# Transformer trunk with softmax attention, retention and gated feed-forward blocks

A Trainium2 kernel in Tile, and a series of changes to it. Each change is traced through the code, then its result is given.

The kernel runs an attention layer, a feed-forward block, a retention layer and a second feed-forward block over 1024 tokens, and closes with an RMS norm. Weights and activations are split into `F32R` high and low parts; TensorE multiplies them in three matmuls per block, and many projections use seven block products named in `PRODUCTS` instead of eight. ScalarE and VectorE evacuate the PSUM banks (after the attention layer, seven of tag `mm` and one of tag `ms`) into SBUF tiles of tags such as `y` and `b`; other SBUF tiles, such as staged weights and their sums, have tags such as `q`, `st`, `wh` and `wl`, and DMAs spill intermediates to DRAM tiles. Reads and writes of each tile give the dependencies from which waits are derived, and a tile whose tag has no free slot waits for the last access to an earlier tile of that tag.

## The inputs

The reference program's inputs, by name, type and shape:

~~~text
x: float32 [1, 1024, 1024]
norm_mix: float32 [2, 1024]
norm_ffn: float32 [2, 1024]
fox_w_in: float32 [1, 1024, 3080]
fox_b_f: float32 [1, 8]
fox_w_out: float32 [1, 1024, 1024]
ret_w_in: float32 [1, 1024, 6144]
ret_w_out: float32 [1, 2048, 1024]
ffn_w_in: float32 [2, 1024, 5632]
ffn_w_out: float32 [2, 2816, 1024]
final_norm: float32 [1024]
~~~

## The kernel

This version passes the check below. Parts that the changes do not touch are left out, as marked.

~~~python
from contextlib import ExitStack
import numpy as np
import concourse.bass as bass
import concourse.bass_isa as bass_isa
import concourse.tile as tile
from concourse import mybir
from concourse._compat import with_exitstack
F32 = mybir.dt.float32
F32R = mybir.dt.float32r
AF = mybir.ActivationFunctionType
ALU = mybir.AluOpType
PSUM = bass.MemoryType.PSUM
DRAM = bass.MemoryType.DRAM
P = 128
S = 1024
D = 1024
KT = D // P
H = 512
TB = S // P
EPS = 1e-6
FOX_HEADS = 8
RET_HEADS = 4
DFF = 2816
FT = DFF // P
CHUNK = 64
VF0 = 256 + FOX_HEADS
@with_exitstack
def trunk(ctx, tc, nc, d, out):
    cp = ctx.enter_context(tc.tile_pool(name="cp", bufs=1))
    yp = ctx.enter_context(tc.tile_pool(name="yp", bufs=16))
    dp = ctx.enter_context(tc.tile_pool(name="dp", bufs=1, space=DRAM))
    def const(name, shape):
        t = cp.tile(shape, F32, tag=name, name=name)
        nc.sync.dma_start(t, d[name])
        return t
    ones = cp.tile([P, P], F32, tag="ones", name="ones")
    nc.gpsimd.memset(ones, 1.0)
    zero = cp.tile([P, P], F32, tag="zero", name="zero")
    nc.scalar.activation(zero, ones, AF.Copy, scale=0.0)
    gains = cp.tile([P, 5, KT], F32, tag="gains", name="gains")
    nc.scalar.dma_start(gains, d["gains"])
    R = cp.tile([P, S], F32, tag="R", name="R")
    cnt = [0]
    def nm(s):
        cnt[0] += 1
        return f"{s}_{cnt[0]}"
    def small(shape, tag, bufs=2):
        return cp.tile(shape, F32, tag=tag, name=nm(tag), bufs=bufs)
    def wload(src, width=512):
        st = wp.tile([P, 512 + 16], F32, tag="st", name=nm("st"), bufs=2)[:, :width]
        nc.sync.dma_start(st, src)
        hi = wp.tile([P, 512 + 16], F32R, tag="wh", name=nm("wh"))[:, :width]
        lo = wp.tile([P, 512 + 16], F32R, tag="wl", name=nm("wl"))[:, :width]
        nc.scalar.copy(hi, st)
        nc.vector.tensor_tensor(lo, st, hi.bitcast(F32), op=ALU.subtract)
        return hi, lo
    def wtile(src, nk):
        parts = []
        for k in range(0, nk, 4):
            n = min(4, nk - k)
            hi, lo = wload(src[:, k * P:(k + n) * P], n * P)
            parts += [(hi[:, j * P:(j + 1) * P], lo[:, j * P:(j + 1) * P]) for j in range(n)]
        return parts
    def split(hi, lo, src):
        nc.scalar.copy(hi, src)
        nc.vector.tensor_tensor(lo, src, hi.bitcast(F32), op=ALU.subtract)
    def xtile():
        return (ap_.tile([P, S], F32R, tag="xh", name=nm("xh")),
                ap_.tile([P, S], F32R, tag="xl", name=nm("xl")))
    def mm3(ps, wts, acts, cols, first=True, last=True):
        n = len(wts)
        for k in range(n):
            wh, wl = wts[k]
            xh, xl = acts[k]
            nc.tensor.matmul(ps, wh, xh[:, cols], start=(first and k == 0), stop=False)
            nc.tensor.matmul(ps, wh, xl[:, cols], start=False, stop=False)
            nc.tensor.matmul(ps, wl, xh[:, cols], start=False, stop=(last and k == n - 1))
    HALF = (slice(0, H), slice(H, S))
    class Norm:
        def __init__(self, gi, pool, tag, acc_tag, bufs=2):
            self.gi, self.pool, self.tag, self.bufs = gi, pool, tag, bufs
            self.acc = [pool.tile([P, H], F32, tag=acc_tag, name=nm("acc"), bufs=2) for _ in range(2)]
            self.xg = []
            self.n = [0, 0]
        def feed(self, kt, halves, hi_lo=True):
            if hi_lo:
                g = gains[:, self.gi, kt:kt + 1]
                hi, lo = xtile()
                for h in range(2):
                    nc.scalar.activation(hi[:, HALF[h]], halves[h], AF.Copy, scale=g)
                    nc.vector.scalar_tensor_tensor(lo[:, HALF[h]], halves[h], g, hi[:, HALF[h]].bitcast(F32),
                                                   op0=ALU.mult, op1=ALU.subtract)
                self.xg.append((hi, lo))
        def square(self, h, src):
            if self.n[h] == 0:
                nc.scalar.activation(self.acc[h], src, AF.Square)
            else:
                q = self.pool.tile([P, H], F32, tag=self.tag, name=nm("sq"), bufs=self.bufs)
                nc.scalar.activation(q, src, AF.Square)
                nc.vector.tensor_tensor(self.acc[h], self.acc[h], q, op=ALU.add)
            self.n[h] += 1
    def rsqrt(v, n, r2=None):
        sd = small([P, n], "rs_a")
        nc.scalar.activation(sd, v, AF.Sqrt)
        r = small([P, n], "rs_b")
        nc.vector.reciprocal(r, sd)
        t = small([P, n], "rs_c")
        nc.vector.tensor_tensor(t, r, r, op=ALU.mult)
        nc.vector.tensor_tensor(t, t, v, op=ALU.mult)
        nc.vector.tensor_scalar(t, t, -0.5, 1.5, op0=ALU.mult, op1=ALU.add)
        if r2 is None:
            r2 = small([P, n], "rs_d")
        nc.vector.tensor_tensor(r2, r, t, op=ALU.mult)
        return r2
    def colsum(acc, mp, mtag):
        ps = mp.tile([P, H], F32, tag=mtag, name=nm("cs"))
        for b in range(4):
            nc.tensor.matmul(ps[:, b:b + 1], acc[:, b * P:(b + 1) * P], ones[:, 0:1], start=True, stop=True)
        return ps
    def rows(col, mp, mtag):
        ps = mp.tile([P, H], F32, tag=mtag, name=nm("rw"))
        for b in range(4):
            nc.tensor.matmul(ps[:, b * P:(b + 1) * P], col[:, b:b + 1].to_broadcast([P, P]), ident,
                             start=True, stop=True)
        return ps
    def rms(norm, mp, mtag, halves=(0, 1)):
        rc = small([P, TB], "rcol", 2)
        for h in halves:
            ps = colsum(norm.acc[h], mp, mtag)
            v = small([P, 4], "rv")
            nc.vector.tensor_scalar(v, ps[:, 0:4], 1.0 / D, EPS, op0=ALU.mult, op1=ALU.add)
            rsqrt(v, 4, rc[:, 4 * h:4 * h + 4])
        for h in halves:
            ps = rows(rc[:, 4 * h:4 * h + 4], mp, mtag)
            nc.scalar.copy(R[:, HALF[h]], ps)
        return rc
    xd = [dp.tile([P, S], F32, tag=f"xd{k}", name=f"xd{k}") for k in range(KT)]
    xd2 = [dp.tile([P, S], F32, tag=f"xe{k}", name=f"xe{k}") for k in range(KT)]
    with ExitStack() as fs:
        fp = fs.enter_context(tc.tile_pool(name="fox", bufs=2, reuse_waits="tile"))
        ap_ = fs.enter_context(tc.tile_pool(name="xg", bufs=KT, reuse_waits="tile"))
        wp = fs.enter_context(tc.tile_pool(name="wp", bufs=5, reuse_waits="tile"))
        mp = fs.enter_context(tc.tile_pool(name="foxp", bufs=1, space=PSUM, reuse_waits="tile"))
        od = [[dp.tile([P, S], F32, tag=f"od{h}{s}", name=f"od{h}{s}") for s in "hl"] for h in range(FOX_HEADS)]
        def mm_ps():
            return mp.tile([P, H], F32, tag="mm", name=nm("mm"), bufs=3)
        def half(tag, bufs=2):
            if tag in ("t", "x"):
                return yp.tile([P, H], F32, tag="y", name=nm(tag))
            return fp.tile([P, H], F32, tag=tag, name=nm(tag), bufs={"rec": 1, "o": 1}.get(tag, bufs))
# ... lines 151 to 164 left out
        def proj_head(idx, evac):
            w = wk0 if idx == 1 else wtile(d["fox_qk"][idx], KT)
            for h in range(2):
                ps = mm_ps()
                mm3(ps, w, xg, HALF[h])
                evac(h, ps)
        def k_head(h):
            kh = fp.tile([P, S], F32R, tag="kh", name=nm("kh"))
            kl = fp.tile([P, S], F32R, tag="kl", name=nm("kl"))
            proj_head(2 * h + 1, lambda b, ps: split(kh[:, HALF[b]], kl[:, HALF[b]], ps))
            return kh, kl
        def q_head(h):
            qh = fp.tile([P, S], F32R, tag="qh", name=nm("qh"))
            ql = fp.tile([P, S], F32R, tag="ql", name=nm("ql"))
            def evac(b, ps):
                t = half("qf")
                nc.vector.tensor_tensor(t, ps, R[:, HALF[b]], op=ALU.mult)
                split(qh[:, HALF[b]], ql[:, HALF[b]], t)
            proj_head(2 * h, evac)
            return qh, ql
        def v_pair(p, rc):
# ... lines 186 to 193 left out
            for b in range(TB):
# ... lines 195 to 202 left out
                vh = fp.tile([P, 256], F32R, tag="vh", name=nm("vh"), bufs=12)
                vl = fp.tile([P, 256], F32R, tag="vl", name=nm("vl"), bufs=12)
# ... lines 205 to 211 left out
        def decay_bias(z):
# ... lines 213 to 236 left out
            ps = mp.tile([P, H], F32, tag="ms", name=nm("c"))
# ... lines 238 to 254 left out
        def attend(h, kk, qq, vs, dk, rks):
# ... lines 256 to 258 left out
            for qb in range(2):
# ... lines 260 to 262 left out
                for kb in range(nkb):
                    dg = kb - 4 * qb
                    c0 = max(0, min(dg, 2)) * P
                    ps = mp.tile([P, H], F32, tag="st", name=nm("st"), bufs=2)
# ... lines 267 to 287 left out
                M = half("M")
                nc.gpsimd.partition_all_reduce(M, mx, channels=P, reduce_op=bass_isa.ReduceOp.max)
                pv = mp.tile([P, H], F32, tag="pv", name=nm("pv"), bufs=2)
                acc = half("acc")
                for kb, (t, c0) in enumerate(ts):
                    nc.vector.tensor_tensor(t[:, c0:], t[:, c0:], M[:, c0:], op=ALU.subtract)
                    nc.scalar.activation(t[:, c0:], t[:, c0:], AF.Exp)
                    ph = fp.tile([P, H], F32R, tag="ph", name=nm("ph"), bufs=3)
                    pl = fp.tile([P, H], F32R, tag="pl", name=nm("pl"), bufs=3)
# ... lines 297 to 322 left out
                oh = fp.tile([P, H], F32R, tag="ph", name=nm("oh"), bufs=3)
                ol = fp.tile([P, H], F32R, tag="pl", name=nm("ol"), bufs=3)
# ... lines 325 to 327 left out
        def reload(h):
            hi, lo = xtile()
            nc.sync.dma_start(hi.bitcast(F32), od[h][0])
            dma = nc.sync.dma_start(lo.bitcast(F32), od[h][1])
            reloads.append(dma.ins)
            return hi, lo
# ... lines 334 to 341 left out
        bf = cp.tile([P, FOX_HEADS], F32, tag="bf", name="bf")
# ... lines 343 to 359 left out
        for n in range(KT):
            w = wtile(d["fox_o"][n], KT)
            hv = []
            for b in range(2):
                tg, nb = (("mm", 3), ("mm", 3), ("mm", 3), ("st", 2), ("st", 2), ("pv", 2))[(2 * n + b) % 6]
                ps = mp.tile([P, H], F32, tag=tg, name=nm("op"), bufs=nb)
# ... lines 366 to 371 left out
                nc.sync.dma_start(xd[n][:, HALF[b]], x)
                hv.append(x)
            xs.append(hv)
    bp = ctx.enter_context(tc.tile_pool(name="big", bufs=56, reuse_waits="tile"))
    yq = ctx.enter_context(tc.tile_pool(name="yq", bufs=4, reuse_waits="tile"))
    sp = ctx.enter_context(tc.tile_pool(name="sp", bufs=6, reuse_waits="tile"))
    mp = ctx.enter_context(tc.tile_pool(name="mp", bufs=1, space=PSUM, reuse_waits="tile"))
    NB = 7
    def bu(s="b"):
        return bp.tile([P, H], F32R, tag="b", name=nm(s))
    def mm_ps():
        return mp.tile([P, H], F32, tag="mm", name=nm("mm"), bufs=NB)
    def qu(s):
        return yq.tile([P, H], F32, tag="q", name=nm(s))
    def bsplit(src, g=None):
        hi, lo = bu(), bu()
        if g is None:
            split(hi, lo, src)
        else:
            nc.scalar.activation(hi, src, AF.Copy, scale=g)
            nc.vector.scalar_tensor_tensor(lo, src, g, hi.bitcast(F32), op0=ALU.mult, op1=ALU.subtract)
        return hi, lo
    class Combos:
        NAMES = ("B11", "T2", "T1", "T3", "B21", "B22", "T4")
        def __init__(self, gi):
            self.gi = gi
            self.t = {n: [None] * 4 for n in self.NAMES}
            self.rest = []
        def feed(self, j, e, o, fresh=True):
            def gained(k, u):
                t = [qu("xg") if k == 0 else yu("xg") for _ in range(2)] if fresh else u
                for h in range(2):
                    nc.scalar.activation(t[h], u[h], AF.Copy, scale=gains[:, self.gi, k:k + 1])
                return t
            e, o = gained(2 * j, e), gained(2 * j + 1, o)
            t1 = sp.tile([P, H], F32, tag="sc", name=nm("t1"), bufs=4)
            t2 = sp.tile([P, H], F32, tag="sc", name=nm("t2"), bufs=4)
            self.t["B11"][j] = bsplit(e[0])
            nc.vector.tensor_tensor(t1, e[1], e[0], op=ALU.subtract)
            nc.vector.tensor_tensor(t2, o[1], t1, op=ALU.subtract)
            self.t["T2"][j] = bsplit(t2)
            self.t["T1"][j] = bsplit(t1)
            nc.vector.tensor_tensor(e[1], o[1], e[1], op=ALU.subtract)
            nc.vector.tensor_tensor(e[0], o[0], t2, op=ALU.subtract)
            self.rest.append({"B21": o[0], "T3": e[1], "B22": o[1], "T4": e[0]})
        def finish(self):
            for n in self.NAMES[3:]:
                for j in range(4):
                    self.t[n][j] = bsplit(self.rest[j][n])
        def get(self, n):
            return self.t[n]
    class Stored:
        def __init__(self, name):
            self.d = {n: dp.tile([P, 4 * H], F32, tag=name + n, name=name + n) for n in Combos.NAMES}
            self.t = {}
        def put(self, j, e, o):
            t1, t2, t4 = qu("t1"), qu("t2"), qu("t4")
            nc.vector.tensor_tensor(t1, e[1], e[0], op=ALU.subtract)
            nc.vector.tensor_tensor(t2, o[1], t1, op=ALU.subtract)
            nc.vector.tensor_tensor(e[1], o[1], e[1], op=ALU.subtract)
            nc.vector.tensor_tensor(t4, o[0], t2, op=ALU.subtract)
            for n, t in zip(Combos.NAMES, (e[0], t2, t1, e[1], o[0], o[1], t4)):
                nc.sync.dma_start(self.d[n][:, j * H:(j + 1) * H], t)
        def get(self, n):
            if n not in self.t:
                self.t[n] = []
                for i in range(2):
                    st = sp.tile([P, 1024], F32, tag="st", name=nm("st"), bufs=5)
                    nc.sync.dma_start(st, self.d[n][:, i * 1024:(i + 1) * 1024])
                    self.t[n] += [bsplit(st[:, HALF[j]]) for j in range(2)]
            return self.t[n]
    def wsplit(src):
        hi = sp.tile([P, 512], F32R, tag="wh", name=nm("wh"))
        lo = sp.tile([P, 512], F32R, tag="wl", name=nm("wl"))
        split(hi, lo, src)
        return hi, lo
    class Blocks:
        def __init__(self, src):
            self.s1, self.ready = None, {}
            sts = []
            for i in range(2):
                st = sp.tile([P, 1024], F32, tag="st", name=nm("st"), bufs=5)
                nc.sync.dma_start(st, src[:, i * 1024:(i + 1) * 1024])
                sts.append(st)
            self.a11, self.a12 = sts[0][:, 0:512], sts[0][:, 512:1024]
            self.a21, self.a22 = sts[1][:, 0:512], sts[1][:, 512:1024]
        def sums(self, early=False):
            if early:
                self.s1, self.s2 = qu("s1"), qu("s2")
            else:
                self.s1 = sp.tile([P, 512], F32, tag="sc", name=nm("s1"), bufs=4)
                self.s2 = sp.tile([P, 512], F32, tag="sc", name=nm("s2"), bufs=4)
            nc.vector.tensor_tensor(self.s1, self.a21, self.a22, op=ALU.add)
            nc.vector.tensor_tensor(self.s2, self.s1, self.a11, op=ALU.subtract)
        def early(self):
            self.ready["A11"] = wsplit(self.a11)
            self.sums(True)
            self.ready["S2"] = wsplit(self.s2)
        def get(self, n):
            if n in self.ready:
                return self.ready[n]
            if n == "A11":
                return wsplit(self.a11)
            if n == "S2":
                return wsplit(self.s2)
            if n == "S1":
                return wsplit(self.s1)
            if n == "S3":
                nc.vector.tensor_tensor(self.a21, self.a11, self.a21, op=ALU.subtract)
                return wsplit(self.a21)
            if n == "A12":
                return wsplit(self.a12)
            if n == "S4":
                nc.vector.tensor_tensor(self.s2, self.a12, self.s2, op=ALU.subtract)
                return wsplit(self.s2)
            return wsplit(self.a22)
    PRODUCTS = (("A11", "B11", "a"), ("S2", "T2", "b"), ("S1", "T1", "c"), ("S3", "T3", "b"),
                ("A12", "B21", "a"), ("S4", "B22", "c"), ("A22", "T4", "b"))
    def yu(s):
        return yp.tile([P, H], F32, tag="y", name=nm(s))
    class Products:
        def __init__(self, src, X):
            self.w, self.X, self.banks = src if isinstance(src, Blocks) else Blocks(src), X, {}
        def __call__(self, i):
            n, t, bk = PRODUCTS[i]
            if n == "S2" and not self.w.s1:
                self.w.sums()
            hi, lo = self.w.get(n)
            tt = self.X.get(t)
            new = bk not in self.banks
            if new:
                self.banks[bk] = mm_ps()
            ps = self.banks[bk]
            for j in range(4):
                js = slice(j * P, (j + 1) * P)
                th, tl = tt[j]
                f = new and j == 0
                nc.tensor.matmul(ps, hi[:, js], th, start=f, stop=False, skip_group_check=not new)
                nc.tensor.matmul(ps, hi[:, js], tl, start=False, stop=False, skip_group_check=not new)
                nc.tensor.matmul(ps, lo[:, js], th, start=False, stop=(j == 3), skip_group_check=not new)
    def pair_acc(src, X, y, first):
        prod = Products(src, X)
        banks = prod.banks
        if first:
            y.update({n: yu(n) for n in ("11", "12", "21", "22")}, p=qu("p"))
        def add(n, bk):
            nc.vector.tensor_tensor(y[n], banks[bk], y[n], op=ALU.add)
        def put(n, bk):
            nc.scalar.copy(y[n], banks[bk]) if first else add(n, bk)
# ... lines 521 to 534 left out
    def paired_out(wsrc, stored, scale_rows, xold):
        ys = [{} for _ in range(4)]
        out = [[None, None] for _ in range(KT)]
        for g, X in enumerate(stored):
            for n in range(4):
# ... lines 540 to 545 left out
                for i in range(2):
                    for h in range(2):
# ... lines 548 to 550 left out
                        xo = sp.tile([P, H], F32, tag="xo", name=nm("xo"), bufs=2)
# ... lines 552 to 554 left out
        return out
    def pair_T(src, X):
        prod = Products(src, X)
        banks = prod.banks
        prod(0)
        p1 = yu("p1")
        nc.scalar.copy(p1, banks["a"])
        prod(1)
        u2 = yu("u2")
        nc.vector.tensor_tensor(u2, banks["b"], p1, op=ALU.add)
        prod(2)
        prod(3)
        u3 = yu("u3")
        nc.vector.tensor_tensor(u3, banks["b"], p1, op=ALU.add)
        c22 = yu("c22")
        nc.vector.tensor_tensor(c22, banks["c"], u3, op=ALU.add)
        prod(4)
        prod(5)
        nc.vector.tensor_tensor(u2, banks["c"], u2, op=ALU.add)
        prod(6)
        nc.vector.tensor_tensor(p1, banks["b"], p1, op=ALU.add)
        return banks["a"], u2, p1, c22, u3
    def pair_N(srcs, X):
# ... lines 578 to 610 left out
        for s in range(2):
            nc.vector.tensor_tensor(u3[s], banks["b"][s], p1[s], op=ALU.add)
            nc.vector.tensor_tensor(c22[s], banks["c"][s], u3[s], op=ALU.add)
        prod(*PRODUCTS[4])
        prod(*PRODUCTS[5])
        for s in range(2):
            nc.vector.tensor_tensor(u2[s], banks["c"][s], u2[s], op=ALU.add)
        prod(*PRODUCTS[6])
        for s in range(2):
            nc.vector.tensor_tensor(p1[s], banks["b"][s], p1[s], op=ALU.add)
            nc.scalar.copy(u3[s], banks["a"][s])
        return u3, u2, p1, c22
    def wtile2(src, nk):
        parts = []
        for k in range(0, nk, 4):
            n = min(4, nk - k)
            st = sp.tile([P, 1024], F32, tag="st", name=nm("st"), bufs=5)
            nc.sync.dma_start(st[:, :n * P], src[:, k * P:(k + n) * P])
            hi = sp.tile([P, 512], F32R, tag="wh", name=nm("wh"))
            lo = sp.tile([P, 512], F32R, tag="wl", name=nm("wl"))
            split(hi[:, :n * P], lo[:, :n * P], st[:, :n * P])
            parts += [(hi[:, j * P:(j + 1) * P], lo[:, j * P:(j + 1) * P]) for j in range(n)]
        return parts
    def mm_u(ps, wts, acts, h):
        n = len(wts)
        for k in range(n):
            wh, wl = wts[k]
            xh, xl = acts[k][h]
            nc.tensor.matmul(ps, wh, xh, start=(k == 0), stop=False)
            nc.tensor.matmul(ps, wh, xl, start=False, stop=False)
            nc.tensor.matmul(ps, wl, xh, start=False, stop=(k == n - 1))
    def load_units(src, gate=None):
        r = []
        st = sp.tile([P, 1024], F32, tag="st", name=nm("st"), bufs=5)
        nc.sync.dma_start(st, src)
        if gate is not None:
            gt = sp.tile([P, 1024], F32, tag="st", name=nm("st"), bufs=5)
            nc.sync.dma_start(gt, gate)
            nc.vector.tensor_tensor(st, st, gt, op=ALU.mult)
        for h in range(2):
            r.append(bsplit(st[:, HALF[h]]))
        return r
    def out_proj(wsrc, y, acts, xnew, gi, nextw):
        norm = Norm(gi, sp, "sc", "sacc", 4)
        X = Combos(gi)
        for n in range(KT):
            if n == KT - 2:
                nw = Blocks(nextw)
                nw.early()
            w = wtile2(wsrc[n, :, -len(acts) * P:], len(acts))
            for h in range(2):
                ps = mm_ps()
                mm_u(ps, w, acts, h)
                u = y[n][h]
                nc.vector.tensor_tensor(u, ps, u, op=ALU.add)
                norm.square(h, u)
                nc.sync.dma_start(xnew[n][:, HALF[h]], u)
            if n % 2:
                X.feed(n // 2, y[n - 1], y[n])
        X.finish()
        return X, norm, nw
    def ffn(i, X, nrm, xold, xnew, last, nw):
        ad = [dp.tile([P, S], F32, tag=f"ad{i}_{f}", name=f"ad{i}_{f}") for f in range(16, FT)]
        stored = [Stored(f"ac{i}_{g}_") for g in range(2)]
        for f in range(FT):
            c11, c12, c21, c22, t = pair_T(nw if f == 0 and nw else d["ffn_in"][i, f], X)
            if f == 0:
                rms(nrm, mp, "ms")
            nc.vector.tensor_tensor(t, c11, R[:, HALF[0]], op=ALU.mult)
            nc.scalar.activation(t, t, AF.Silu)
            nc.vector.tensor_tensor(c12, c12, R[:, HALF[1]], op=ALU.mult)
            nc.scalar.activation(c12, c12, AF.Silu)
            nc.vector.tensor_tensor(c21, c21, t, op=ALU.mult)
            nc.vector.tensor_tensor(c22, c22, c12, op=ALU.mult)
            if f < 16:
                if f % 2 == 0:
                    even = (c21, c22)
                else:
                    stored[f // 8].put(f % 8 // 2, even, (c21, c22))
                continue
            nc.vector.tensor_tensor(c21, c21, R[:, HALF[0]], op=ALU.mult)
            nc.vector.tensor_tensor(c22, c22, R[:, HALF[1]], op=ALU.mult)
            nc.sync.dma_start(ad[f - 16][:, HALF[0]], c21)
            nc.sync.dma_start(ad[f - 16][:, HALF[1]], c22)
        y = paired_out(d["ffn_out_pairs"][i], stored, True, xold)
        wsrc = d["ffn_out"][i]
        acts = [load_units(t) for t in ad]
        if not last:
            return out_proj(wsrc, y, acts, xnew, 2, d["ret_qk"][1])
        norm = Norm(4, sp, "sc", "sacc", 4)
        ws = []
        for n in range(KT):
            w = []
            for k in (0, 4):
                wid = min(4, len(ad) - k) * P
                st = sp.tile([P, 1024], F32, tag="st", name=nm("st"), bufs=5)[:, :wid]
                nc.sync.dma_start(st, wsrc[n, :, k * P:k * P + wid])
                hi, lo = bu()[:, :wid], bu()[:, :wid]
                split(hi, lo, st)
                w += [(hi[:, j * P:(j + 1) * P], lo[:, j * P:(j + 1) * P]) for j in range(wid // P)]
            ws.append(w)
        for h in range(2):
            for n in range(KT):
                u = y[n][h]
                ps = mm_ps()
                mm_u(ps, ws[n], acts, h)
                nc.vector.tensor_tensor(u, ps, u, op=ALU.add)
                norm.square(h, u)
            rms(norm, mp, "ms", (h,))
            for n in range(KT):
                u = y[n][h]
                nc.vector.scalar_tensor_tensor(u, u, gains[:, 4, n:n + 1], R[:, HALF[h]],
                                               op0=ALU.mult, op1=ALU.mult)
                nc.sync.dma_start(out[:, n, HALF[h]], u)
        return None
    X = Combos(1)
    for j in range(4):
        X.feed(j, xs[2 * j], xs[2 * j + 1], False)
    X.finish()
    X, nrm, nw = ffn(0, X, norm, xd, xd2, False, None)
    qd = [[dp.tile([P, S], F32, tag=f"qd{k}", name=f"qd{k}") for k in range(2 * h, 2 * h + 2)] for h in range(RET_HEADS)]
    kd = [[dp.tile([P, S], F32, tag=f"kd{k}", name=f"kd{k}") for k in range(2 * h, 2 * h + 2)] for h in range(RET_HEADS)]
    vd = [dp.tile([P, 2 * D], F32, tag=f"vd{k}", name=f"vd{k}") for k in range(TB)]
    gd = [dp.tile([P, S], F32, tag=f"gd{k}", name=f"gd{k}") for k in range(16)]
    zd = [dp.tile([P, S], F32, tag=f"zd{k}", name=f"zd{k}") for k in range(16)]
    gpn = const("ret_gpn", [P, 2, RET_HEADS, TB])
    cos, sin = [qu("cos") for _ in range(2)], [qu("sin") for _ in range(2)]
    for h in range(2):
        nc.sync.dma_start(cos[h], d["ret_cos"][:, HALF[h]])
        nc.sync.dma_start(sin[h], d["ret_sin"][:, HALF[h]])
    def rotated(src, dst):
        c11, c12, c21, c22, t = pair_T(src, X)
        for h, (t1, t2) in enumerate(((c11, c21), (c12, c22))):
            m1, m2 = yu("m1"), yu("m2")
            m3 = t if h == 0 else yu("m3")
            nc.vector.tensor_tensor(m1, t1, cos[h], op=ALU.mult)
            nc.vector.tensor_tensor(m2, t1, sin[h], op=ALU.mult)
            nc.vector.tensor_tensor(m3, t2, sin[h], op=ALU.mult)
            nc.vector.tensor_tensor(t2, t2, cos[h], op=ALU.mult)
            nc.gpsimd.tensor_tensor(m1, m1, m3, op=ALU.subtract)
            nc.gpsimd.tensor_tensor(m2, m2, t2, op=ALU.add)
            nc.sync.dma_start(dst[0][:, HALF[h]], m1)
            nc.sync.dma_start(dst[1][:, HALF[h]], m2)
    def values(h):
        cc = pair_N((d["ret_v"][2 * h], d["ret_v"][2 * h + 1]), X)
        for i, c in enumerate(cc):
            th, ch = i % 2, i // 2
            for s in range(2):
                for b in range(2):
                    col = h * 512 + ch * 256
                    nc.sync.dma_start(vd[4 * th + 2 * s + b][:, col:col + 256], c[s][:, b * 256:(b + 1) * 256])
    def gates(p):
        c11, c12, c21, c22, t = pair_T(d["ret_g"][p], X)
        if p == 0:
            rcs.append(rms(nrm, mp, "ms"))
        for k, h, c in ((0, 0, c11), (0, 1, c12), (1, 0, c21), (1, 1, c22)):
            o = t if c is c11 else c
            nc.vector.tensor_tensor(o, c, R[:, HALF[h]], op=ALU.mult)
            nc.scalar.activation(o, o, AF.Silu)
            nc.sync.dma_start(gd[2 * p + k][:, HALF[h]], o)
    rcs = []
    for h in range(RET_HEADS):
        rotated(nw if h == 0 else d["ret_qk"][1 + 2 * h], kd[h])
        gates(2 * h)
        rotated(d["ret_qk"][2 * h], qd[h])
        values(h)
        gates(2 * h + 1)
    rc = rcs[0]
    r2 = small([P, TB], "r2", 1)
    nc.vector.tensor_tensor(r2, rc, rc, op=ALU.mult)
    kap = small([P, RET_HEADS, TB], "kap", 1)
    rho = small([P, RET_HEADS, TB], "rho", 1)
    rho2 = small([P, RET_HEADS, TB], "rho2", 1)
    for h in range(RET_HEADS):
        nc.vector.tensor_tensor(kap[:, h, :], gpn[:, 0, h, :], r2, op=ALU.mult)
        nc.vector.tensor_tensor(rho[:, h, :], gpn[:, 1, h, :], rc, op=ALU.mult)
    nc.vector.tensor_tensor(rho2, rho, rho, op=ALU.mult)
    mask = qu("mask")
    nc.sync.dma_start(mask, d["ret_mask"])
    def load_v(h, b):
        st = sp.tile([P, 1024], F32, tag="st", name=nm("st"), bufs=5)[:, :512]
        nc.sync.dma_start(st, vd[b][:, h * 512:(h + 1) * 512])
        sm = small([P, 1], "vsum", 3)
        hi, lo = bu(), bu()
        nc.scalar.activation(hi, st, AF.Copy, accum_out=sm)
        m = small([P, 1], "vmean", 3)
        nc.vector.tensor_scalar(m, sm, -1.0 / 512, None, op0=ALU.mult)
        nc.scalar.activation(hi, st, AF.Identity, bias=m)
        nc.vector.scalar_tensor_tensor(lo, st, m, hi.bitcast(F32), op0=ALU.add, op1=ALU.subtract)
        return hi, lo
    def load_k(h):
        ks, kf = [], []
        for e in range(2):
            st = sp.tile([P, 1024], F32, tag="st", name=nm("st"), bufs=5)
# ... lines 805 to 824 left out
    def state(kt, vv):
        r = []
        for e in range(2):
            ps = mm_ps()
            es = slice(e * P, (e + 1) * P)
            for b in range(4):
                kh, kl = kt[b]
                vh, vl = vv[b]
                nc.tensor.matmul(ps, kh[:, es], vh, start=(b == 0), stop=False)
                nc.tensor.matmul(ps, kh[:, es], vl, start=False, stop=False)
                nc.tensor.matmul(ps, kl[:, es], vh, start=False, stop=(b == 3))
            r.append(bsplit(ps))
        return r
    heads = {}
    def prepare(h):
        kk, kt = load_k(h)
        qq = [load_units(qd[h][e]) for e in range(2)]
        vv = [load_v(h, b) for b in range(TB)]
        heads[h] = [kk, kt, qq, vv, None, []]
    def scores(h, ib, dg):
# ... lines 845 to 855 left out
        ah = sp.tile([P, H], F32R, tag="wh", name=nm("ah"))
        al = sp.tile([P, H], F32R, tag="wl", name=nm("al"))
# ... lines 858 to 863 left out
        tmp = sp.tile([P, H], F32, tag="sc", name=nm("atd"), bufs=4)[:, :P]
# ... lines 865 to 871 left out
        return ah, al
    def weighted(h, ib, dg, a, yps):
        ah, al = a
        vh, vl = heads[h][3][4 * ib + dg]
        c0 = min(dg, 2) * P
        for vt in range(4):
            vs = slice(vt * P, (vt + 1) * P)
            nc.tensor.matmul(yps[vt][:, c0:], vh[:, vs], ah[:, c0:], start=(ib == 0 and dg == 0), stop=False)
            nc.tensor.matmul(yps[vt][:, c0:], vh[:, vs], al[:, c0:], start=False, stop=False)
            nc.tensor.matmul(yps[vt][:, c0:], vl[:, vs], ah[:, c0:], start=False, stop=(dg == 3))
    def crossed(h, yps):
        qq, st_ = heads[h][2], heads[h][4]
        for vt in range(4):
            vs = slice(vt * P, (vt + 1) * P)
            for e in range(2):
                sh, sl = st_[e]
                qh, ql = qq[e][1]
                nc.tensor.matmul(yps[vt], sh[:, vs], qh, start=(e == 0), stop=False)
                nc.tensor.matmul(yps[vt], sh[:, vs], ql, start=False, stop=False)
                nc.tensor.matmul(yps[vt], sl[:, vs], qh, start=False, stop=False)
    def finish(h, ib, yps):
        acc = sp.tile([P, H], F32, tag="sacc", name=nm("yacc"), bufs=2)
        ys = []
        for vt in range(4):
            y = yu("yt")
            nc.scalar.copy(y, yps[vt])
            if vt == 0:
                nc.scalar.activation(acc, y, AF.Square)
            else:
                sq = yu("sq")
                nc.scalar.activation(sq, y, AF.Square)
                nc.vector.tensor_tensor(acc, acc, sq, op=ALU.add)
            ys.append(y)
        cs = colsum(acc, mp, "ms")
        var = small([P, 4], "yv")
        rs = slice(4 * ib, 4 * ib + 4)
        nc.vector.scalar_tensor_tensor(var, cs[:, 0:4], 1.0 / 512, rho2[:, h, rs], op0=ALU.mult, op1=ALU.mult)
        nc.vector.tensor_scalar(var, var, EPS, None, op0=ALU.add)
        r = rsqrt(var, 4)
        fac = small([P, 4], "yf")
        nc.vector.tensor_tensor(fac, r, rho[:, h, rs], op=ALU.mult)
        fb = rows(fac, mp, "ms")
        for vt in range(4):
            nc.vector.tensor_tensor(ys[vt], ys[vt], fb, op=ALU.mult)
            if h < 1:
                g = yu("g")
                nc.sync.dma_start(g, gd[4 * h + vt][:, HALF[ib]])
                nc.vector.tensor_tensor(ys[vt], ys[vt], g, op=ALU.mult)
            nc.sync.dma_start(zd[4 * h + vt][:, HALF[ib]], ys[vt])
    prepare(0)
    heads[0][4] = state(heads[0][1], heads[0][3])
    stages = [(h, ib) for h in range(RET_HEADS) for ib in range(2)]
    a = [scores(0, 0, dg) for dg in range(4)]
    for i, (h, ib) in enumerate(stages):
        nxt = stages[i + 1] if i < 7 else None
        if ib == 1 and nxt:
            prepare(h + 1)
        yps = [mm_ps() for _ in range(4)]
        if ib == 1:
            crossed(h, yps)
        an = []
        for dg in range(4):
            if nxt:
                an.append(scores(*nxt, dg))
            weighted(h, ib, dg, a[dg], yps)
        a = an
        finish(h, ib, yps)
        if ib == 1 and nxt:
            heads[h + 1][4] = state(heads[h + 1][1], heads[h + 1][3])
    zg = list(zip(zd, [None] * (4 * 1) + gd[4 * 1:]))
    y = [[None, None] for _ in range(KT)]
    acts = [load_units(*t) for t in zg[:8]]
    for n in range(KT):
        w = wtile2(d["ret_o"][n], 8)
        for h in range(2):
            ps = mm_ps()
            mm_u(ps, w, acts, h)
            y[n][h] = yu("y")
            xo = sp.tile([P, H], F32, tag="xo", name=nm("xo"), bufs=2)
            nc.sync.dma_start(xo, xd2[n][:, HALF[h]])
            nc.vector.tensor_tensor(y[n][h], ps, xo, op=ALU.add)
    X, nrm, nw = out_proj(d["ret_o"], y, [load_units(*t) for t in zg[8:]], xd, 3, d["ffn_in"][1, 0])
    ffn(1, X, nrm, xd, None, True, nw)
def _cols(w, width):
    k, n = w.shape
    return np.ascontiguousarray(
        w.reshape(k // P, P, n // width, width).transpose(2, 1, 0, 3).reshape(n // width, P, (k // P) * width))
def _alt(w, i):
    k, n = w.shape
    return w.reshape(k, n // 256, 2, P)[:, :, i].reshape(k, n // 2)
def _quad(u, v, js):
    r = [w.reshape(KT // 2, 2, P, -1)[list(js)].transpose(2, 1, 0, 3).reshape(P, 2, -1) for w in (u, v)]
    return np.ascontiguousarray(np.concatenate(r, axis=1).reshape(P, -1))
def _pairs(u, v, width):
    n = u.shape[1] // width
    return np.stack([_quad(u[:, i * width:(i + 1) * width], v[:, i * width:(i + 1) * width], range(4)) for i in range(n)])
def _col_pairs(w):
    return _pairs(_alt(w, 0), _alt(w, 1), P)
# ... lines 970 to 989 left out
def kernel(**inputs):
# ... lines 991 to 993 left out
    arr = _constants()
    def cols(v):
        return v.reshape(-1, KT, P).transpose(2, 0, 1)
    arr["xT"] = np.ascontiguousarray(a["x"][0].T.reshape(KT, P, S).transpose(1, 0, 2))
# ... lines 998 to 1019 left out
    d = {k: nc.dram_tensor(k, v.shape, mybir.dt.from_np(v.dtype), kind="ExternalInput").ap() for k, v in arr.items()}
    out = nc.dram_tensor("outT", (P, KT, S), F32, kind="ExternalOutput").ap()
# ... lines 1022 to 1027 left out
~~~

## The check

Each version is built for the chip and then run in the instruction-level simulator with its race detector on. The run must end, and the outputs must be finite and agree with the reference within bounds. A version can fail by a data race (a PSUM bank conflict among them), a semaphore race, a deadlock, NaN or inf, wrong values, a read of memory that it has not written, or a refusal by the build. The simulator fills memory that was never written with NaN and refuses most reads of bytes that still belong to an earlier tile. Tile gives a tile its slot at its first write; tiles of one tag take their slots in the order in which the code first writes them, while other ready work may be reordered; a deadlock over slots is found when the kernel is built.

## Change 1, to the kernel above

~~~diff
--- before.py
+++ after.py
@@ -91,13 +91,14 @@
                     nc.vector.scalar_tensor_tensor(lo[:, HALF[h]], halves[h], g, hi[:, HALF[h]].bitcast(F32),
                                                    op0=ALU.mult, op1=ALU.subtract)
                 self.xg.append((hi, lo))
-        def square(self, h, src):
-            if self.n[h] == 0:
-                nc.scalar.activation(self.acc[h], src, AF.Square)
+        def square(self, h, src, cols=slice(0, H), first=None):
+            acc = self.acc[h][:, cols]
+            if self.n[h] == 0 if first is None else first:
+                nc.scalar.activation(acc, src, AF.Square)
             else:
-                q = self.pool.tile([P, H], F32, tag=self.tag, name=nm("sq"), bufs=self.bufs)
+                q = self.pool.tile([P, H], F32, tag=self.tag, name=nm("sq"), bufs=self.bufs)[:, :cols.stop - cols.start]
                 nc.scalar.activation(q, src, AF.Square)
-                nc.vector.tensor_tensor(self.acc[h], self.acc[h], q, op=ALU.add)
+                nc.vector.tensor_tensor(acc, acc, q, op=ALU.add)
             self.n[h] += 1
     def rsqrt(v, n, r2=None):
         sd = small([P, n], "rs_a")
@@ -112,14 +113,14 @@
             r2 = small([P, n], "rs_d")
         nc.vector.tensor_tensor(r2, r, t, op=ALU.mult)
         return r2
-    def colsum(acc, mp, mtag):
+    def colsum(acc, mp, mtag, nb=4):
         ps = mp.tile([P, H], F32, tag=mtag, name=nm("cs"))
-        for b in range(4):
+        for b in range(nb):
             nc.tensor.matmul(ps[:, b:b + 1], acc[:, b * P:(b + 1) * P], ones[:, 0:1], start=True, stop=True)
         return ps
-    def rows(col, mp, mtag):
+    def rows(col, mp, mtag, nb=4):
         ps = mp.tile([P, H], F32, tag=mtag, name=nm("rw"))
-        for b in range(4):
+        for b in range(nb):
             nc.tensor.matmul(ps[:, b * P:(b + 1) * P], col[:, b:b + 1].to_broadcast([P, P]), ident,
                              start=True, stop=True)
         return ps
@@ -631,11 +632,11 @@
             split(hi[:, :n * P], lo[:, :n * P], st[:, :n * P])
             parts += [(hi[:, j * P:(j + 1) * P], lo[:, j * P:(j + 1) * P]) for j in range(n)]
         return parts
-    def mm_u(ps, wts, acts, h):
+    def mm_u(ps, wts, acts, h, cols=slice(0, H)):
         n = len(wts)
         for k in range(n):
             wh, wl = wts[k]
-            xh, xl = acts[k][h]
+            xh, xl = (t[:, cols] for t in acts[k][h])
             nc.tensor.matmul(ps, wh, xh, start=(k == 0), stop=False)
             nc.tensor.matmul(ps, wh, xl, start=False, stop=False)
             nc.tensor.matmul(ps, wl, xh, start=False, stop=(k == n - 1))
@@ -709,19 +710,26 @@
                 split(hi, lo, st)
                 w += [(hi[:, j * P:(j + 1) * P], lo[:, j * P:(j + 1) * P]) for j in range(wid // P)]
             ws.append(w)
-        for h in range(2):
+        for c0, c1 in ((0, 512), (512, 768), (768, 1024)):
+            h, wid = c0 // H, c1 - c0
+            cs = slice(c0 - h * H, c1 - h * H)
+            us = []
             for n in range(KT):
-                u = y[n][h]
+                u = y[n][h][:, cs]
                 ps = mm_ps()
-                mm_u(ps, ws[n], acts, h)
-                nc.vector.tensor_tensor(u, ps, u, op=ALU.add)
-                norm.square(h, u)
-            rms(norm, mp, "ms", (h,))
+                mm_u(ps[:, :wid], ws[n], acts, h, cs)
+                nc.vector.tensor_tensor(u, ps[:, :wid], u, op=ALU.add)
+                norm.square(h, u, cs, n == 0)
+                nc.scalar.activation(u, u, AF.Copy, scale=gains[:, 4, n:n + 1])
+                us.append(u)
+            nb = wid // P
+            ps = colsum(norm.acc[h][:, cs], mp, "ms", nb)
+            v = small([P, nb], "rv")
+            nc.vector.tensor_scalar(v, ps[:, 0:nb], 1.0 / D, EPS, op0=ALU.mult, op1=ALU.add)
+            ps = rows(rsqrt(v, nb), mp, "ms", nb)
             for n in range(KT):
-                u = y[n][h]
-                nc.vector.scalar_tensor_tensor(u, u, gains[:, 4, n:n + 1], R[:, HALF[h]],
-                                               op0=ALU.mult, op1=ALU.mult)
-                nc.sync.dma_start(out[:, n, HALF[h]], u)
+                nc.vector.tensor_tensor(us[n], us[n], ps[:, :wid], op=ALU.mult)
+                nc.sync.dma_start(out[:, n, c0:c1], us[n])
         return None
     X = Combos(1)
     for j in range(4):
~~~

The closing loop of the last `ffn` now works in column groups of 512, 256 and 256, scales each `u` by its gain in place, and multiplies it by the `rows` result straight from PSUM. Two things are to be checked: whether `norm.square` reads each `u` before the in-place gain overwrites it, and whether each group starts and sums only its own columns of `norm.acc[h]`.

`norm.square(h, u, cs, n == 0)` stands before `nc.scalar.activation(u, u, AF.Copy, scale=gains[:, 4, n:n + 1])`. Both touch the same columns of the same `y[n][h]` tile, so the in-place write depends on the read by `AF.Square`. The sum of squares sees `u` without its gain.

The three groups give `h` and `cs` as 0 with 0:512, 1 with 0:256, and 1 with 256:512. `first` is `n == 0`, so each group's first square writes its own columns of `acc` and seven more add to them, whatever `self.n[1]` has reached. `colsum` receives that slice with `nb` of 4, 2 and 2 and fills exactly `ps[:, 0:nb]`. Each column is one matmul, and the Trainium skill ("PSUM — Partial Sum Buffer") states that starting a group clears status bits, not data.

`mm_u` cuts `xh` and `xl` to `cs`, matching `ps[:, :wid]`. `rows` writes `nb` × 128 = `wid` columns, all that the last multiply reads. The single `ms` slot passes on after `v`, then after eight multiplies.

Verdict: it passes the check.

Result: the version passed the check.

## Change 2, to the kernel above

~~~diff
--- before.py
+++ after.py
@@ -770,7 +770,7 @@
             nc.sync.dma_start(gd[2 * p + k][:, HALF[h]], o)
     rcs = []
     for h in range(RET_HEADS):
-        rotated(nw if h == 0 else d["ret_qk"][1 + 2 * h], kd[h])
+        rotated(d["ret_qk"][2 * h + 1], kd[h])
         gates(2 * h)
         rotated(d["ret_qk"][2 * h], qd[h])
         values(h)
@@ -913,11 +913,12 @@
         fb = rows(fac, mp, "ms")
         for vt in range(4):
             nc.vector.tensor_tensor(ys[vt], ys[vt], fb, op=ALU.mult)
-            if h < 1:
-                g = yu("g")
-                nc.sync.dma_start(g, gd[4 * h + vt][:, HALF[ib]])
-                nc.vector.tensor_tensor(ys[vt], ys[vt], g, op=ALU.mult)
-            nc.sync.dma_start(zd[4 * h + vt][:, HALF[ib]], ys[vt])
+            if True:
+                nc.sync.dma_start(zd[4 * h + vt][:, HALF[ib]], ys[vt])
+                continue
+            g = yu("g")
+            nc.sync.dma_start(g, gd[4 * h + vt][:, HALF[ib]])
+            nc.vector.tensor_tensor(ys[vt], ys[vt], g, op=ALU.mult)
     prepare(0)
     heads[0][4] = state(heads[0][1], heads[0][3])
     stages = [(h, ib) for h in range(RET_HEADS) for ib in range(2)]
~~~

The first `rotated` call now loads its weights from `d["ret_qk"]` instead of taking `nw`, and `finish` stores `ys` to `zd` without multiplying by `gd` for any head. Two things are to be checked: whether the `st`, `q`, `wh` and `wl` slots taken by the unconsumed `nw` are released for later tiles, and whether every `zd` tile is multiplied by its `gd` tile exactly once.

`Blocks` takes 2 of 5 `st` slots, and `nw.early()` takes 2 of 6 `wh`, 2 of 6 `wl` and 2 of 4 `q`. A slot is released after the last access to its tile. With `nw` unconsumed after the first `out_proj`, those last accesses are among the add into `s1`, the subtract into `s2` and the two `wsplit` calls inside `early`, whose data come from the weight DMAs alone. The slots come free for `cos`, `sin` and later weights. At `h == 0` the index `2 * h + 1` is 1, the row that `out_proj` was given as `nextw`, so the keys are the same.

`finish` now takes `if True:`, stores `ys[vt]` and continues, so its multiply by `g` is never reached. The other gating is in `load_units`, fed from `zip(zd, [None] * (4 * 1) + gd[4 * 1:])`. Entries 4 to 15 carry their `gd` tile and are multiplied once. Entries 0 to 3 carry `None`.

The four tiles of head 0, `zd[0]` to `zd[3]`, are thus never gated. They are 4 of the 16 contraction tiles of `d["ret_o"]`, so finite but wrong values reach the output.

Verdict: it gives wrong values.

Result: the version gave wrong values.

~~~text
output 0 (1, 1024, 1024): relative error 3.771e-01 (under 2e-2 is asked for); farthest at (0, 104, 173): -0.375720739364624 for -2.131895065307617
~~~

## Change 3, to the kernel above

~~~diff
--- before.py
+++ after.py
@@ -430,7 +430,7 @@
             nc.vector.tensor_tensor(t2, o[1], t1, op=ALU.subtract)
             nc.vector.tensor_tensor(e[1], o[1], e[1], op=ALU.subtract)
             nc.vector.tensor_tensor(t4, o[0], t2, op=ALU.subtract)
-            for n, t in zip(Combos.NAMES, (e[0], t2, t1, e[1], o[0], o[1], t4)):
+            for n, t in zip(Combos.NAMES, (e[0], t2, t1, o[0], e[1], o[1], t4)):
                 nc.sync.dma_start(self.d[n][:, j * H:(j + 1) * H], t)
         def get(self, n):
             if n not in self.t:
@@ -654,7 +654,7 @@
         norm = Norm(gi, sp, "sc", "sacc", 4)
         X = Combos(gi)
         for n in range(KT):
-            if n == KT - 2:
+            if n == KT - 1:
                 nw = Blocks(nextw)
                 nw.early()
             w = wtile2(wsrc[n, :, -len(acts) * P:], len(acts))
~~~

The tuple that `Stored.put` zips with `Combos.NAMES` now has `o[0]` before `e[1]`, and `out_proj` builds `nw` one iteration later. Two things are to be checked: whether each tile is stored in `self.d` under the name by which `PRODUCTS` fetches it, and whether `nw` finds its `st`, `q`, `wh` and `wl` slots at `n == KT - 1` without a circular wait.

`Combos.NAMES` still reads `("B11", "T2", "T1", "T3", "B21", "B22", "T4")`. `zip` works by position, so the fourth name, `T3`, now meets `o[0]`, and the fifth, `B21`, meets `e[1]`. By then `e[1]` holds `o[1]` minus `e[1]`, the value that `Combos.feed` names `T3`, while `o[0]` is the value it names `B21`. `self.d["T3"]` and `self.d["B21"]` therefore hold each other's data.

`Stored.get` fetches by name. `PRODUCTS` pairs `"S3"` with `"T3"` and `"A12"` with `"B21"`, so two of the seven products multiply the wrong block. Both blocks are `[P, H]`, so no shape check objects. Both calls of `ffn` hand `stored` to `paired_out`, and the wrong sums run on to the output.

At `n == 7`, `feed` with `j == 0` holds 2 of 4 `q` slots, and `s1` and `s2` take the other two. `nw` and the one remaining `wtile2` need 2 + 2 of 5 `st` and 2 + 2 of 6 `wh` and `wl`. The weights of `nw` are kernel inputs, so no circle forms; only the values are wrong.

Verdict: it gives wrong values.

Result: the version gave wrong values.

~~~text
output 0 (1, 1024, 1024): relative error 7.540e-01 (under 2e-2 is asked for); farthest at (0, 709, 466): -3.606250047683716 for 1.0675270557403564
~~~

## Change 4, on top of change 1

~~~diff
--- before.py
+++ after.py
@@ -720,8 +720,9 @@
                 mm_u(ps[:, :wid], ws[n], acts, h, cs)
                 nc.vector.tensor_tensor(u, ps[:, :wid], u, op=ALU.add)
                 norm.square(h, u, cs, n == 0)
-                nc.scalar.activation(u, u, AF.Copy, scale=gains[:, 4, n:n + 1])
-                us.append(u)
+                v = yu("v")[:, :wid]
+                nc.scalar.activation(v, u, AF.Copy, scale=gains[:, 4, n:n + 1])
+                us.append(v)
             nb = wid // P
             ps = colsum(norm.acc[h][:, cs], mp, "ms", nb)
             v = small([P, nb], "rv")
~~~

The gain-scaled values in the closing loop of the last `ffn` now go to a new tile `yu("v")` instead of overwriting `u`. Two things are to be checked: whether `us` keeps each scaled tile for the final multiply although the name `v` is rebound, and whether the 16-slot tag `y` can give `v` a slot at its first write while `y[n][h]` tiles are still to be read.

`us.append(v)` puts the tile slice itself into the list. The later `v = small([P, nb], "rv")` binds the name to another tile and leaves the list alone, so the final multiply finds all eight scaled slices in `us`.

Tag `y` of `yp` has 16 slots. `paired_out` keeps four dictionaries, and `y.update` puts four `yu` tiles into each: 16 tiles, which the closing loop uses as `y[n][h]`, 8 × 2. They are updated in place, so all 16 slots are taken when the first `v` is to be written. `y[0][0]` is released after its last reader, which is that very `AF.Copy` into `v`. `y[1][0]` to `y[7][0]` wait for the copies into their own `v`, and `y[n][1]` for copies in the second and third groups. Those tiles come after the first `v` in the order of tag `y`. No slot can come free before the first `v` has one.

The squares still proceed, so `rows` of the first group takes the single `ms` slot. Its readers multiply the missing `us[n]`, and the second group's `colsum` waits for that slot. The build finds the deadlock.

Verdict: it deadlocks.

Result: the version deadlocked.

~~~text
DeadlockException: Deadlock detected!
Tile v_4818_23793 (needed by I-23794, InstActivation from kernel.py::724) is waiting for a slot of tag 'y' of pool 'yp' (bufs=16); all of that tag's slots are held by 11_4395_22186, 11_4491_22463, 11_4517_22600, 11_4543_22737, 12_4396_22187, 12_4492_22464, 12_4518_22601, 12_4544_22738, 21_4397_22188, 21_4493_22465, 21_4519_22602, 21_4545_22739, 22_4398_22189, 22_4494_22466, 22_4520_22603, 22_4546_22740.
Tile cs_4870_24206 (needed by I-24207, InstMatmult from kernel.py::119) is waiting for a slot of tag 'ms' of pool 'mp' (bufs=1); all of that tag's slots are held by rw_4846_23987.
If the tiles on a line above must be live at the same time, raise bufs= for their tag or give some of them another tag.
  line 1031, in kernel: with tile.TileContext(nc, schedule_with_timeline_sim=True) as tc:
~~~

## Change 5, to the kernel above

~~~diff
--- before.py
+++ after.py
@@ -392,7 +392,7 @@
             nc.vector.scalar_tensor_tensor(lo, src, g, hi.bitcast(F32), op0=ALU.mult, op1=ALU.subtract)
         return hi, lo
     class Combos:
-        NAMES = ("B11", "T2", "T1", "T3", "B21", "B22", "T4")
+        NAMES = ("B11", "T2", "T1", "B21", "T3", "B22", "T4")
         def __init__(self, gi):
             self.gi = gi
             self.t = {n: [None] * 4 for n in self.NAMES}
@@ -430,7 +430,7 @@
             nc.vector.tensor_tensor(t2, o[1], t1, op=ALU.subtract)
             nc.vector.tensor_tensor(e[1], o[1], e[1], op=ALU.subtract)
             nc.vector.tensor_tensor(t4, o[0], t2, op=ALU.subtract)
-            for n, t in zip(Combos.NAMES, (e[0], t2, t1, e[1], o[0], o[1], t4)):
+            for n, t in zip(Combos.NAMES, (e[0], t2, t1, o[0], e[1], o[1], t4)):
                 nc.sync.dma_start(self.d[n][:, j * H:(j + 1) * H], t)
         def get(self, n):
             if n not in self.t:
@@ -654,7 +654,7 @@
         norm = Norm(gi, sp, "sc", "sacc", 4)
         X = Combos(gi)
         for n in range(KT):
-            if n == KT - 2:
+            if n == KT - 1:
                 nw = Blocks(nextw)
                 nw.early()
             w = wtile2(wsrc[n, :, -len(acts) * P:], len(acts))
~~~

`Combos.NAMES` and the tuple in `Stored.put` both exchange the places of `T3` and `B21`, and `out_proj` builds `nw` one iteration later. Two things are to be checked: whether every user of `NAMES` still pairs each name with its own data, and whether the new order of first writes in `Combos.finish` and the later `nw` can always obtain their slots.

`Combos.__init__` and `Stored.__init__` use `NAMES` only as dictionary keys and in the tags and names of DRAM tiles. `finish` walks `NAMES[3:]`, now `B21`, `T3`, `B22`, `T4`, and reads `self.rest[j][n]`, a dictionary that `feed` fills by name. `put` pairs by position: the fourth entry is `B21` with `o[0]`, the fifth `T3` with `e[1]`, which already holds `o[1]` minus `e[1]`. The other five pairs keep their places, so each name meets its own data.

A `Combos` needs 7 × 4 × 2 = 56 tiles of tag `b`, which has 56 slots. `feed` writes 24 of them beside the 24 or 32 that `acts` holds, at most 56. For slots, the 32 of `finish` wait only for the `mm_u` matmuls that precede them, and then all fit, so their order among themselves cannot block.

At `n == 7`, `s1` and `s2` take the two `q` slots beside the two that `feed` holds for `k == 0`. `nw` and `wtile2` need 2 + 2 of 5 `st` and 2 + 2 of 6 `wh` and `wl`. `nw` loads kernel inputs, so nothing it waits for waits on it.

Verdict: it passes the check.

Result: the version passed the check.

## Change 6, on top of change 5

~~~diff
--- before.py
+++ after.py
@@ -654,7 +654,7 @@
         norm = Norm(gi, sp, "sc", "sacc", 4)
         X = Combos(gi)
         for n in range(KT):
-            if n == KT - 1:
+            if n == KT - 2:
                 nw = Blocks(nextw)
                 nw.early()
             w = wtile2(wsrc[n, :, -len(acts) * P:], len(acts))
~~~

`out_proj` builds `nw` and runs `nw.early()` at `n == KT - 2` instead of `n == KT - 1`. Two things are to be checked: whether the `st`, `wh` and `wl` slots left over suffice for the two `wtile2` calls that follow, and whether the `q` slots for `s1` and `s2` are available beside those that `X.feed` holds until `X.finish`.

`Blocks` takes 2 of 5 `st` slots, and `nw.early()` takes 2 of 6 `wh` and 2 of 6 `wl`. `len(acts)` is 6 or 8, so each `wtile2` makes two passes, and the calls at `n` of 6 and 7 need four tiles each of `st`, `wh` and `wl`. Four `wh` and four `wl` slots are left, which is enough. Three `st` slots are left; the fourth load waits for the first, which is released once its `split` has read it. That `split` has its `wh` and `wl` slots, so the wait ends.

`gained` calls `qu("xg")` only for `k == 0`, in the feed at `n == 1`. These two tiles stay in `self.rest` as `T3` and `T4` until `finish`. `s1` and `s2` fill the other two of the 4 `q` slots. The feed at `n == 7` has `k` of 6 and 7 and uses `yu`, so it asks for no `q`.

The next `q` tiles, `cos` and `sin` or those of `put`, wait for the two `xg` tiles, which `finish` reads, or for `s1` and `s2`. The products of `pair_T` read `s1` and `s2` without needing the waiting tiles, so no circle closes.

Verdict: it passes the check.

Result: the version passed the check.

## Change 7, on top of change 5

~~~diff
--- before.py
+++ after.py
@@ -455,21 +455,12 @@
                 sts.append(st)
             self.a11, self.a12 = sts[0][:, 0:512], sts[0][:, 512:1024]
             self.a21, self.a22 = sts[1][:, 0:512], sts[1][:, 512:1024]
-        def sums(self, early=False):
-            if early:
-                self.s1, self.s2 = qu("s1"), qu("s2")
-            else:
-                self.s1 = sp.tile([P, 512], F32, tag="sc", name=nm("s1"), bufs=4)
-                self.s2 = sp.tile([P, 512], F32, tag="sc", name=nm("s2"), bufs=4)
+        def sums(self):
+            self.s1 = sp.tile([P, 512], F32, tag="sc", name=nm("s1"), bufs=4)
+            self.s2 = sp.tile([P, 512], F32, tag="sc", name=nm("s2"), bufs=4)
             nc.vector.tensor_tensor(self.s1, self.a21, self.a22, op=ALU.add)
             nc.vector.tensor_tensor(self.s2, self.s1, self.a11, op=ALU.subtract)
-        def early(self):
-            self.ready["A11"] = wsplit(self.a11)
-            self.sums(True)
-            self.ready["S2"] = wsplit(self.s2)
         def get(self, n):
-            if n in self.ready:
-                return self.ready[n]
             if n == "A11":
                 return wsplit(self.a11)
             if n == "S2":
@@ -491,10 +482,10 @@
         return yp.tile([P, H], F32, tag="y", name=nm(s))
     class Products:
         def __init__(self, src, X):
-            self.w, self.X, self.banks = src if isinstance(src, Blocks) else Blocks(src), X, {}
+            self.w, self.X, self.banks = Blocks(src), X, {}
         def __call__(self, i):
             n, t, bk = PRODUCTS[i]
-            if n == "S2" and not self.w.s1:
+            if n == "S2":
                 self.w.sums()
             hi, lo = self.w.get(n)
             tt = self.X.get(t)
@@ -650,13 +641,10 @@
         for h in range(2):
             r.append(bsplit(st[:, HALF[h]]))
         return r
-    def out_proj(wsrc, y, acts, xnew, gi, nextw):
+    def out_proj(wsrc, y, acts, xnew, gi):
         norm = Norm(gi, sp, "sc", "sacc", 4)
         X = Combos(gi)
         for n in range(KT):
-            if n == KT - 1:
-                nw = Blocks(nextw)
-                nw.early()
             w = wtile2(wsrc[n, :, -len(acts) * P:], len(acts))
             for h in range(2):
                 ps = mm_ps()
@@ -668,12 +656,12 @@
             if n % 2:
                 X.feed(n // 2, y[n - 1], y[n])
         X.finish()
-        return X, norm, nw
-    def ffn(i, X, nrm, xold, xnew, last, nw):
+        return X, norm
+    def ffn(i, X, nrm, xold, xnew, last):
         ad = [dp.tile([P, S], F32, tag=f"ad{i}_{f}", name=f"ad{i}_{f}") for f in range(16, FT)]
         stored = [Stored(f"ac{i}_{g}_") for g in range(2)]
         for f in range(FT):
-            c11, c12, c21, c22, t = pair_T(nw if f == 0 and nw else d["ffn_in"][i, f], X)
+            c11, c12, c21, c22, t = pair_T(d["ffn_in"][i, f], X)
             if f == 0:
                 rms(nrm, mp, "ms")
             nc.vector.tensor_tensor(t, c11, R[:, HALF[0]], op=ALU.mult)
@@ -696,7 +684,7 @@
         wsrc = d["ffn_out"][i]
         acts = [load_units(t) for t in ad]
         if not last:
-            return out_proj(wsrc, y, acts, xnew, 2, d["ret_qk"][1])
+            return out_proj(wsrc, y, acts, xnew, 2)
         norm = Norm(4, sp, "sc", "sacc", 4)
         ws = []
         for n in range(KT):
@@ -725,9 +713,9 @@
         return None
     X = Combos(1)
     for j in range(4):
-        X.feed(j, xs[2 * j], xs[2 * j + 1], False)
+        X.feed(j, xs[2 * j], xs[2 * j + 1])
     X.finish()
-    X, nrm, nw = ffn(0, X, norm, xd, xd2, False, None)
+    X, nrm = ffn(0, X, norm, xd, xd2, False)
     qd = [[dp.tile([P, S], F32, tag=f"qd{k}", name=f"qd{k}") for k in range(2 * h, 2 * h + 2)] for h in range(RET_HEADS)]
     kd = [[dp.tile([P, S], F32, tag=f"kd{k}", name=f"kd{k}") for k in range(2 * h, 2 * h + 2)] for h in range(RET_HEADS)]
     vd = [dp.tile([P, 2 * D], F32, tag=f"vd{k}", name=f"vd{k}") for k in range(TB)]
@@ -770,7 +758,7 @@
             nc.sync.dma_start(gd[2 * p + k][:, HALF[h]], o)
     rcs = []
     for h in range(RET_HEADS):
-        rotated(nw if h == 0 else d["ret_qk"][1 + 2 * h], kd[h])
+        rotated(d["ret_qk"][2 * h + 1], kd[h])
         gates(2 * h)
         rotated(d["ret_qk"][2 * h], qd[h])
         values(h)
@@ -913,11 +901,12 @@
         fb = rows(fac, mp, "ms")
         for vt in range(4):
             nc.vector.tensor_tensor(ys[vt], ys[vt], fb, op=ALU.mult)
-            if h < 1:
-                g = yu("g")
-                nc.sync.dma_start(g, gd[4 * h + vt][:, HALF[ib]])
-                nc.vector.tensor_tensor(ys[vt], ys[vt], g, op=ALU.mult)
-            nc.sync.dma_start(zd[4 * h + vt][:, HALF[ib]], ys[vt])
+            if True:
+                nc.sync.dma_start(zd[4 * h + vt][:, HALF[ib]], ys[vt])
+                continue
+            g = yu("g")
+            nc.sync.dma_start(g, gd[4 * h + vt][:, HALF[ib]])
+            nc.vector.tensor_tensor(ys[vt], ys[vt], g, op=ALU.mult)
     prepare(0)
     heads[0][4] = state(heads[0][1], heads[0][3])
     stages = [(h, ib) for h in range(RET_HEADS) for ib in range(2)]
@@ -938,9 +927,8 @@
         finish(h, ib, yps)
         if ib == 1 and nxt:
             heads[h + 1][4] = state(heads[h + 1][1], heads[h + 1][3])
-    zg = list(zip(zd, [None] * (4 * 1) + gd[4 * 1:]))
     y = [[None, None] for _ in range(KT)]
-    acts = [load_units(*t) for t in zg[:8]]
+    acts = [load_units(t) for t in zd[:8]]
     for n in range(KT):
         w = wtile2(d["ret_o"][n], 8)
         for h in range(2):
@@ -950,8 +938,8 @@
             xo = sp.tile([P, H], F32, tag="xo", name=nm("xo"), bufs=2)
             nc.sync.dma_start(xo, xd2[n][:, HALF[h]])
             nc.vector.tensor_tensor(y[n][h], ps, xo, op=ALU.add)
-    X, nrm, nw = out_proj(d["ret_o"], y, [load_units(*t) for t in zg[8:]], xd, 3, d["ffn_in"][1, 0])
-    ffn(1, X, nrm, xd, None, True, nw)
+    X, nrm = out_proj(d["ret_o"], y, [load_units(z, g) for z, g in zip(zd[8:], gd[8:])], xd, 3)
+    ffn(1, X, nrm, xd, None, True)
 def _cols(w, width):
     k, n = w.shape
     return np.ascontiguousarray(
~~~

The early `Blocks` path and `nw` are removed, the first `Combos` is fed with `fresh=True`, and gating leaves `finish`, with `load_units` receiving `gd` only for `zd[8:]`. Two things are to be checked: whether the fresh `xg` tiles can obtain `q` and `y` slots while `xs` holds its tiles, and whether every `zd` tile is multiplied by its `gd` tile before the projection.

`gained` with `fresh` writes copies: two `q` tiles for `k == 0`, two `y` tiles for every other `k`. `xs` holds 8 × 2 = 16 tiles and tag `y` has 16 slots. The copies for `k == 0` take 2 of 4 `q` slots, after which `feed` works on the copies, and the two slots of `xs[0]` pass to `k == 1`. The chain goes on in this way to `k == 7`. The copies carry the same gain, so the first `Combos` gets its tiles and its values.

`finish` takes `if True:`, stores `ys[vt]` to `zd[4 * h + vt]` and continues, so its multiply by `g` is unreachable for all four heads. Gating is left to `load_units`, which multiplies only when `gate` is given. `[load_units(z, g) for z, g in zip(zd[8:], gd[8:])]` gates tiles 8 to 15, heads 2 and 3. `acts = [load_units(t) for t in zd[:8]]` passes no gate for tiles 0 to 7, heads 0 and 1.

Eight of the 16 contraction tiles of `d["ret_o"]` enter `mm_u` without their SiLU gate. The numbers stay finite, but the retention output and all that follows is wrong.

Verdict: it gives wrong values.

Result: the version gave wrong values.

~~~text
output 0 (1, 1024, 1024): relative error 5.169e-01 (under 2e-2 is asked for); farthest at (0, 30, 22): -1.5033419132232666 for 1.0913670063018799
~~~
